# A change to a kernel

A Trainium2 kernel in Tile. Each change is traced through the code before it is run; then its result is given, and at the end why.

## The inputs

From the reference program:

~~~python
D_MODEL = 1024
BATCH = 1
SEQ = 1024
DEPTH = 1
EPS = 1e-6
POOL_WINDOWS = (2, 4, 8, 16)
N_POOL_GROUPS = len(POOL_WINDOWS)
POOL_WIDTH = D_MODEL // 2
POOL_GC = POOL_WIDTH // N_POOL_GROUPS
HEAD_DIM = 64
N_Q_HEADS = (D_MODEL // 2) // HEAD_DIM
N_KV_HEADS = 2
GROUP = N_Q_HEADS // N_KV_HEADS
ATTN_WIDTH = N_Q_HEADS * HEAD_DIM
KV_WIDTH = N_KV_HEADS * HEAD_DIM
WINDOW = 128
BLOCK = 128
NEG_INF = -1e30
ROPE_THETA = 500000.0
ROT_DIM = HEAD_DIM // 4
N_BRANCHES = 2
GATE_WIDTH = N_BRANCHES * D_MODEL
IN_SPLITS = (POOL_WIDTH, POOL_WIDTH + ATTN_WIDTH, POOL_WIDTH + ATTN_WIDTH + KV_WIDTH,
             POOL_WIDTH + ATTN_WIDTH + 2 * KV_WIDTH)
IN_WIDTH = POOL_WIDTH + ATTN_WIDTH + 2 * KV_WIDTH + GATE_WIDTH
D_FF = 4 * D_MODEL
kernel_name = "hybrid_pool_swa_sink_gated_block"
_drawn_inputs = setup_inputs
def setup_inputs(seed: int = 0) -> dict:
    key = jax.random.key(seed)
    ks = jax.random.split(key, 16)
    nrm = jax.random.normal
    f32 = jnp.float32
    def gain(k):
        return 1.0 + 0.1 * nrm(k, (DEPTH, D_MODEL), f32)
    return {
        "x": nrm(ks[0], (BATCH, SEQ, D_MODEL), f32),
        "g_mix_pre": gain(ks[1]),
        "w_in": nrm(ks[2], (DEPTH, D_MODEL, IN_WIDTH), f32) * D_MODEL ** -0.5,
        "b_in": 0.02 * nrm(ks[3], (DEPTH, IN_WIDTH), f32),
        "w_pool": nrm(ks[4], (DEPTH, N_POOL_GROUPS, POOL_GC, POOL_GC), f32) * POOL_GC ** -0.5,
        "pool_scale": 1.0 + 0.1 * nrm(ks[5], (DEPTH, POOL_WIDTH), f32),
        "attn_sinks": 0.5 * nrm(ks[6], (DEPTH, N_Q_HEADS), f32),
        "w_branch_pool": nrm(ks[7], (DEPTH, POOL_WIDTH, D_MODEL), f32) * POOL_WIDTH ** -0.5,
        "w_branch_attn": nrm(ks[8], (DEPTH, ATTN_WIDTH, D_MODEL), f32) * ATTN_WIDTH ** -0.5,
        "w_out": nrm(ks[9], (DEPTH, D_MODEL, D_MODEL), f32) * D_MODEL ** -0.5,
        "g_mix_post": gain(ks[10]),
        "g_mlp_pre": gain(ks[11]),
        "w_up": nrm(ks[12], (DEPTH, D_MODEL, D_FF), f32) * D_MODEL ** -0.5,
        "w_down": nrm(ks[13], (DEPTH, D_FF, D_MODEL), f32) * D_FF ** -0.5,
        "g_mlp_post": gain(ks[14]),
    }
def setup_inputs(seed=0):
    import zlib
    import numpy as np
    out = dict(_drawn_inputs(seed))
    spreads = {}
    factors = {'b_in': 3.3, 'attn_sinks': 8.0}
    for name, (base, spread) in spreads.items():
        noise = np.random.default_rng([zlib.crc32(name.encode()), seed]).standard_normal(out[name].shape)
        drawn = base * np.exp(spread * noise) if base else spread * noise
        out[name] = __import__('jax').numpy.asarray(drawn.astype(out[name].dtype))
    for name, factor in factors.items():
        out[name] = (out[name] * factor).astype(out[name].dtype)
    return out
~~~

## The kernel

This version passes the check below. Parts that the changes do not touch are left out, as marked.

~~~python
import numpy as np
from contextlib import ExitStack
import concourse.bass as bass
import concourse.tile as tile
from concourse import mybir
from concourse._compat import with_exitstack
F32 = mybir.dt.float32
F32R = mybir.dt.float32r
AF = mybir.ActivationFunctionType
ALU = mybir.AluOpType
AX = mybir.AxisListType
P = 128
S = 1024
D = 1024
NT = S // P
NK = D // P
# ... lines 17 to 26 left out
PASSES = ((0, 0), (0, 1), (1, 0))
# ... lines 28 to 40 left out
def block_kernel(ctx: ExitStack, tc, xt, x, consts, vecs, sinks, b_qkv, g_post, g_mlp, g_mlp_post,
# ... lines 42 to 45 left out
    bcp = ctx.enter_context(tc.tile_pool(name="bcp", bufs=2))
    st = ctx.enter_context(tc.tile_pool(name="st", bufs=3))
    wp = ctx.enter_context(tc.tile_pool(name="wp", bufs=6))
# ... lines 49 to 51 left out
    z_dram, y_dram, u_dram = (spill[i:j] for i, j in ((0, 16), (16, 20), (20, 24)))
    cnt = [0]
    def nm(s):
        cnt[0] += 1
        return f"{s}_{cnt[0]}"
    def stage(shape):
        return st.tile([P] + shape, F32, tag="st", name=nm("st"))
    def wslot(shape):
        return wp.tile([P] + shape, F32R, tag="wh", name=nm("wh"))
    yp_pool = tc.tile_pool(name="yy", bufs=4, side="right")
    yy = yp_pool.__enter__()
    ga_ = ctx.enter_context(tc.tile_pool(name="ga", bufs=6))
    ap_pool = tc.tile_pool(name="ap", bufs=1)
    ap_ = ap_pool.__enter__()
    def at(tag, bufs, shape, dt=F32):
        return ap_.tile([P] + shape, dt, tag=tag, name=nm(tag), bufs=bufs)
    def bank(tag, shape=None):
        return psum["pool"].tile([P] + (shape or [512]), F32, tag=tag, name=nm(tag), bufs=psum["bufs"][tag])
    def small(n=8, tag="sm"):
        return sp.tile([P, n], F32, tag=tag, name=nm(tag))
    def flat(t):
        return t.rearrange("p a b -> p (a b)")
    def f32(ap):
        return ap.bitcast(F32)
    def split(hi, lo, src, eng=dve, first=None):
        if first is None:
            act.copy(hi, src)
        else:
            first.tensor_copy(hi, src)
        eng.tensor_tensor(lo, src, f32(hi), ALU.subtract)
# ... lines 82 to 139 left out
    xpool = tc.tile_pool(name="xp", bufs=16, side="right", reuse_waits="tile")
    xp = xpool.__enter__()
# ... lines 142 to 144 left out
        for j, (xh, h) in enumerate(PASSES):
# ... lines 146 to 150 left out
        for j, (xh, h) in enumerate(PASSES):
# ... lines 152 to 170 left out
    for k in range(NK):
# ... lines 172 to 191 left out
        q = wslot([2, 512]) if k < 6 else ga_.tile([P, 2, 512], F32R, tag="ga", name=nm("wq"))
        if k % 2 == 0:
            wkv.append(ga_.tile([P, 2, 2, 256], F32R, tag="ga", name=nm("wkv")))
# ... lines 195 to 254 left out
    def post_qkv(n):
# ... lines 256 to 262 left out
        split(qt[:, 0, :], qt[:, 1, :], bt)
        ks = slice(n * P, (n + 1) * P)
        split(khi[:, ks], klo[:, ks], bk[:, :P])
        qts[n] = qt
        vf = at("vf", 3, [2, HD])
# ... lines 268 to 270 left out
        if n:
            dv = at("df", 1, [2, HD])
            pool.tensor_tensor(dv, vf, vfs.pop(n - 1), ALU.subtract)
# ... lines 274 to 281 left out
    def score(n, g):
# ... lines 283 to 285 left out
        if g == 0:
            scores[n] = at("s8", 3, [2, 4, P])
        s4 = scores[n][:, :, 2 * g:2 * g + 2, :]
        sb = bank("sc", [2, 2, 256])
        for i in range(2):
            m = 2 * g + i
            for j, (qx, kx) in enumerate(((0, klo), (1, khi), (0, khi))):
                for kv in range(2):
                    r = slice(kv * HD, (kv + 1) * HD)
                    pe.matmul(sb[:, kv, i, :nk], qt[r, qx, m * P:(m + 1) * P], kx[r, k0:k0 + nk],
                              start=j == 0, stop=j == 2)
        act.copy(s4, sb[:, :, :, nk - P:nk])
        prev[n, g] = s4, sb[:, :, :, :P] if n else wide(neg)
    prev, soft = {}, {}
    def score_prev(n, g):
        s4, other = prev.pop((n, g))
        dve.copy_predicated(s4, wide(from_prev), other)
# ... lines 303 to 315 left out
    def softmax_scale(n):
        s8, nmx, es, den = soft.pop(n)
# ... lines 318 to 321 left out
    def attend_t(n):
        s8 = scores.pop(n)
        pt = [at("s4", 4, [NH, P], F32R) for _ in range(2)]
# ... lines 325 to 328 left out
        split(*(flat(t) for t in pt), bs.rearrange("p a b k -> p (a b k)"))
        probs[n] = pt, None
    def attend_own(n):
        if n:
            pt = probs[n][0]
            pc = [at("s4", 4, [NH, P], F32R) for _ in range(2)]
# ... lines 335 to 338 left out
    def attend_v(n):
        pt, pc = probs.pop(n)
# ... lines 341 to 344 left out
        for j, (kv, v, p, ph) in enumerate(mms):
# ... lines 346 to 348 left out
        act.copy(flat(yt), flat(yb))
# ... lines 350 to 353 left out
    def attend_store(q, n, yt, kv, h, **how):
        q.dma_start(y_dram[:, kv * HD:(kv + 1) * HD, n * P:(n + 1) * P].rearrange("m p q -> p m q"),
                    yt[h * HD:(h + 1) * HD, kv, :].rearrange("p (m q) -> p m q", q=P), **how)
    def attend_sum(n):
        yt = halves.pop(n)
# ... lines 359 to 361 left out
    def make_rb():
        row = z_dram[0][0]
        nc.sync.dma_start(row.rearrange("(n p) -> p n", p=P), r1)
        nc.sync.dma_start(rb, row.unsqueeze(0).broadcast_to([P, S]))
    def load_w(src, shape):
        ws = stage(shape)
        nc.sync.dma_start(ws, src)
        hi, lo = wslot(shape), wslot(shape)
        split(hi, lo, ws)
        return hi, lo
    def mm_fm(bs, whi, wlo, rhs, nk):
        for k in range(nk):
            for th in range(2):
                for hl in range(2):
                    pe.matmul(bs[th], whi[:, k, :], rhs(k, hl, th), start=k == 0 and hl == 0, stop=False)
            for th in range(2):
                pe.matmul(bs[th], wlo[:, k, :], rhs(k, 0, th), start=False, stop=k == nk - 1)
    def xr(k, hl, th):
        return xs_[k][th][:, hl, :]
    OPERAND = {1: "B11", 2: "B21", 3: "B22", 4: "T4", 5: "T1", 6: "T2", 7: "T3"}
    class Pairs:
        def __init__(self, src, big, result, close_first, close0, close1, close_third):
# ... lines 384 to 387 left out
            self.X = {n: [None] * 4 for n in OPERAND.values()}
            self.raw, self.w, self.sums, self.f0, self.b1 = {}, {}, {}, {}, {}
        def load(self, f, t=None):
            t = stage([NK, P]) if t is None else t
            nc.sync.dma_start(t, self.src[f])
            self.raw[f] = t
        def operand(self, p, i):
            r0, r1_ = self.raw[2 * p], self.raw.get(2 * p + 1)
            if i in (5, 6, 3):
                if p not in self.sums:
                    self.sums[p] = ga_.tile([P, 2, 4, P], F32, tag="ga", name=nm("ws"))
                    dve.tensor_tensor(self.sums[p][:, 0], r1_[:, :4], r1_[:, 4:], ALU.add)
                src, s2 = self.sums[p][:, 0], self.sums[p][:, 1]
                if i == 6:
                    dve.tensor_tensor(s2, src, r0[:, :4], ALU.subtract)
                    src = s2
                elif i == 3:
                    src = r0[:, 4:]
                    dve.tensor_tensor(src, src, s2, ALU.subtract)
            elif i == 7:
                src = r0[:, :4]
                dve.tensor_tensor(src, r0[:, :4], r1_[:, :4], ALU.subtract)
            else:
                src = r0[:, :4] if i == 1 else r0[:, 4:] if i == 2 else r1_[:, 4:]
            t = self.big([2, 4, P]) if i in (5, 6, 7) and p else wslot([2, 4, P])
            split(t[:, 0], t[:, 1], src)
            self.w[p, i] = t[:, 0], t[:, 1]
        def both(self, p, i, j, src, tile_):
            hi, lo = tile_([2, 4, P]), tile_([2, 4, P])
            split(hi, lo, src)
            self.w[p, i], self.w[p, j] = (hi[:, 0], lo[:, 0]), (hi[:, 1], lo[:, 1])
        def sums56(self, p):
            r0, r1_ = self.raw[2 * p], self.raw[2 * p + 1]
            t = self.sums[p] = ga_.tile([P, 2, 4, P], F32, tag="ga", name=nm("ws"))
            dve.tensor_tensor(t[:, 0], r1_[:, :4], r1_[:, 4:], ALU.add)
            dve.tensor_tensor(t[:, 1], t[:, 0], r0[:, :4], ALU.subtract)
        def sums37(self, p):
            r0, r1_ = self.raw[2 * p], self.raw[2 * p + 1]
            dve.tensor_tensor(r0[:, 4:], r0[:, 4:], self.sums[p][:, 1], ALU.subtract)
            dve.tensor_tensor(r0[:, :4], r0[:, :4], r1_[:, :4], ALU.subtract)
        def split56(self, p, tile_):
            self.both(p, 5, 6, self.sums.pop(p), tile_)
        def split37(self, p, tile_):
            self.both(p, 7, 3, self.raw[2 * p].rearrange("p (a k) n -> p a k n", a=2), tile_)
        def prepare(self, p):
            self.load(2 * p)
            self.operand(p, 1)
            self.operand(p, 2)
        def mm(self, b, p, i, kts=range(4), after=False):
            w, xo = self.w[p, i], self.X[OPERAND[i]]
            for kt in kts:
                for j, (wh, xh) in enumerate(PASSES):
                    x_ = xo[kt][xh] if isinstance(xo[kt], tuple) else xo[kt][:, xh, :]
                    pe.matmul(b, w[wh][:, kt, :], x_, start=not after and kt == 0 and j == 0,
                              stop=kt == 3 and j == 2, skip_group_check=after)
        def m1(self, p, b, f=None, chain=None):
# ... lines 444 to 446 left out
            if chain is None:
                act.copy(self.f0[p][:, 512:], b)
            else:
                self.start(p, chain, b)
        def start(self, p, b, src=None):
            act.copy(b, self.f0[p][:, 512:] if src is None else src)
            self.chain[p] = b
        def m6(self, p):
            b = self.chain[p]
            self.mm(b, p, 6, after=True)
            act.copy(self.f0[p][:, 512:], b)
# ... lines 458 to 460 left out
        def m7(self, p, f1):
            b = self.chain[p]
            self.mm(b, p, 7, after=True)
            act.copy(f1[:, 512:], b)
            dve.tensor_tensor(f1[:, 512:], f1[:, 512:], self.fifth[p], ALU.add)
            self.f1[p] = f1
        def m4(self, p):
            b = self.chain.pop(p)
            self.mm(b, p, 4, after=True)
            self.close_third(2 * p + 1, self.f1.pop(p), b)
        def m3(self, p):
            f0, b = self.f0.pop(p), self.fifth.pop(p)
            u2 = f0[:, 512:]
            self.mm(b, p, 3, after=True)
            dve.tensor_tensor(u2, u2, b, ALU.add)
            self.close0(2 * p, f0)
        def m2(self, p):
            b = self.b1.pop(p)
            self.mm(b, p, 2, after=True)
            self.close_first(self.f0[p][:, :512], b)
        def rest(self, p, f1, b6, b7, b5, done=(), then=None, b4=None):
            f0 = self.f0.pop(p)
# ... lines 483 to 497 left out
            if b4 is None:
                self.mm(b7, p, 4, after=True)
# ... lines 500 to 504 left out
            self.mm(b5, p, 3, after=True)
# ... lines 506 to 509 left out
    def flush(todo):
        while todo:
            todo.pop(0)()
    def ar(shape):
        return ga_.tile([P] + shape, F32R, tag="ga", name=nm("ar"))
    def half(p, i):
        if i == 1:
            gt.f0[p] = ga_.tile([P, S], F32, tag="ga", name=nm("f0"))
        f, b = gt.f0[p], bank("mm")
        for kt in range(4):
            gt.mm(b, p, i, (kt,))
            if kt == 1:
                for th in range(2):
                    if hurry[0]:
                        due[th].append(lambda th=th: flush(between[th]))
                    else:
                        flush(between[th])
            yield 3 * 0.227
        act.copy(f[:, 512:] if i == 1 else f[:, :512], b)
        if i == 2:
            nc.sync.dma_start(f_spill(p), gt.f0.pop(p))
    def load_wb(gi):
        ws = stage([D])
        nc.sync.dma_start(ws, w_bp[gi])
        def parts():
            hi, lo = wb[gi] = wslot([D]), wslot([D])
            sc = vec[:, V_PS + gi:V_PS + gi + 1]
            act.activation(hi, ws, AF.Identity, scale=sc)
            dve.scalar_tensor_tensor(lo, ws, sc, f32(hi), ALU.mult, ALU.subtract)
        (lazy if gi > 1 else between[0]).append(parts)
    def wb_mm(gi):
        whi, wlo = wb[gi]
        t = ga_.tile([P, D], F32, tag="ga", name=nm("wt"))
        bs = [bank("mm") for _ in range(2)]
        for dj, b in enumerate(bs):
            if dj:
                yield 3 * 0.227
            for j, (ph, w) in enumerate(((0, whi), (1, whi), (0, wlo))):
                pe.matmul(b, wpts[0][:, ph, gi, :], w[:, dj * 512:(dj + 1) * 512], start=j == 0, stop=j == 2)
        for dj, b in enumerate(bs):
            act.copy(t[:, dj * 512:(dj + 1) * 512], b)
# ... lines 551 to 556 left out
    def others():
        for n in range(4, NT):
            bq[n] = bank("mm")
            for k in range(NK):
                mm_q(n, k, bq[n])
                if n == NT - 1 and k == 3:
                    flush(between[0])
                    flush(between[1])
                if k == NK - 1:
                    pre_q(n)
                yield 3 * 0.227
            if n == 5:
                gt.load(2 * spilled[0])
                between[0].append(lambda: gt.operand(spilled[0], 1))
            bkv[n] = bank("mm", [1, 256])
            for k in range(NK):
                mm_kv(n, k)
                if k == NK - 1:
# ... lines 575 to 577 left out
        gt.load(2 * spilled[1])
        steps = [(p, i) for p in spilled + (6, 7) for i in (1, 2)]
        for j, (p, i) in enumerate(steps[:16]):
            if j == 0:
                between[0].append(lambda: gt.operand(*steps[1]))
                between[0].append(lambda: gt.operand(*steps[2]))
            between[0].append(lambda j=j: gt.operand(*steps[j + 3]))
            if i == 1:
                gt.load(2 * steps[j + 4][0])
# ... lines 587 to 602 left out
            owed[0] -= c
    chains = {}
    def chain_start(gi):
        f = chains[gi][0]
        act.activation(f, f, AF.Identity, bias=vec[:, V_BU + gi:V_BU + gi + 1])
        nc.sync.dma_start(u_dram[gi], f)
        chains[gi] = f, 1
    def chain_steps(gis):
        for gi in gis:
            f, step = chains[gi]
            if gi % 2 == 0:
                t = g32([S])
            elif 2 * step < WINDOWS[gi]:
# ... lines 616 to 623 stand in the diff
        u = pool_raw[gi] = yy.tile([P, S], F32, tag="y", name=nm("d"))
        nc.sync.dma_start(u, u_dram[gi])
    def pool_diff(gi):
        w, (src, step), u = WINDOWS[gi], chains.pop(gi), pool_raw[gi]
        dve.scalar_tensor_tensor(u[:, w - 1:], src[:, w - 1:], 1.0 / w, u[:, w - 1:], ALU.mult, ALU.subtract)
        dve.tensor_tensor(src[:, :w - 1], src[:, :w - 1], cst[:, C_CNT:C_CNT + w - 1], ALU.mult)
        dve.tensor_tensor(u[:, :w - 1], src[:, :w - 1], u[:, :w - 1], ALU.subtract)
    def pool_split(gi):
        ysp[gi] = [flat(yp_tile([2, 512])) for _ in range(2)]
        split(*ysp[gi], pool_raw.pop(gi))
    def gate_first(f, b):
        act.copy(f, b)
    def gate_close(m, f):
        gate_finish(m, f)
    def gate_finish(m, f):
# ... lines 639 to 641 left out
        else:
            gate_sigmoid(m, f)
    def gate_sigmoid(m, f):
        act.activation(f, f, AF.Sigmoid, bias=vec[:, V_BG + m:V_BG + m + 1])
        nc.scalar.dma_start(z_dram[m], f)
    def gate_close_third(m, f, b):
        act.copy(f[:, :512], b)
        gate_close(m, f)
    def gate_result():
        return flat(yy.tile([P, 2, 512], F32, tag="y", name=nm("z")))
    gt = Pairs([w_g[i] for i in range(16)] + [w_u[i] for i in range(4)], ar, gate_result, gate_first, gate_close,
               gate_close, gate_close_third)
    raw_x = {}
    def load_x(kt, place):
        for k in (kt, 4 + kt):
            t = place()
            nc.sync.dma_start(t, xt[k])
            raw_x.setdefault(kt, []).append(t)
# ... lines 660 to 662 left out
    def sum_gate(kt):
        gb = vec[:, V_G + 4 + kt:V_G + 5 + kt]
        a0, a1, b0, b1 = (t[:, th * 512:(th + 1) * 512] for t in raw_x[kt] for th in range(2))
        dve.tensor_tensor(a0, a1, a0, ALU.subtract)
        dve.scalar_tensor_tensor(a1, b1, gb, a1, ALU.mult, ALU.subtract)
        dve.scalar_tensor_tensor(b1, b1, gb, a0, ALU.mult, ALU.subtract)
        dve.scalar_tensor_tensor(b0, b0, gb, b1, ALU.mult, ALU.subtract)
    def split_gate(kt, place):
        for names, src in zip((("T1", "T3"), ("T4", "T2")), raw_x.pop(kt)):
            hi, lo = place(), place()
            split(flat(hi), flat(lo), src)
            for i, n in enumerate(names):
                gt.X[n][kt] = hi[:, i, :], lo[:, i, :]
    for kt in range(4):
        for n, (k, th) in (("B11", (kt, 0)), ("B21", (4 + kt, 0)), ("B22", (4 + kt, 1))):
            gt.X[n][kt] = xs_[k][th]
    LOW, HIGH = range(4), range(4, 8)
    with tc.manual_schedule(engines={mybir.EngineType.PE, mybir.EngineType.DVE, mybir.EngineType.Activation}):
        rsqrt(r1, ssq[:, :NT], NT)
# ... lines 682 to 713 left out
        wps = stage([4, P])
        nc.sync.dma_start(wps, w_pool)
        wpt = yy.tile([P, 2, 4, P], F32R, tag="y", name="wpt")
        split(wpt[:, 0], wpt[:, 1], wps)
        wpts.append(wpt)
        fill(3.7)
        for n in range(NT):
# ... lines 721 to 723 left out
            if n + 1 < NT:
# ... lines 725 to 734 left out
            else:
                fill(4.0)
                split_gate(0, lambda: xp.tile([P, 2, 512], F32R, tag="x", name=nm("T")))
# ... lines 738 to 741 left out
            flush(due[0])
            flush(due[1])
            hurry[0] = n < NT - 3
            fill(1.2 if n < NT - 1 else 0.0)
            hurry[0] = False
            if n + 2 < NT:
                score_all(n + 2)
                score_prev(n + 2, 0)
                score_prev(n + 2, 1)
            flush(due[1])
            fill({5: 2.0, 6: 2.6, 7: 0.0}.get(n, 0.6))
            if n + 3 < NT:
                post_qkv(n + 3)
# ... lines 755 to 760 stand in the diff
                softmax_max(n + 2)
            if n:
                attend_sum(n - 1)
        gt.sums56(8)
        gt.sums37(8)
        fill(1e3)
        flush(between[0])
        flush(between[1])
        gt.operand(7, 2)
        gt.load(18)
        attend_sum(NT - 1)
    ap_pool.__exit__(None, None, None)
    psa_pool.__exit__(None, None, None)
    psum["pool"] = ctx.enter_context(tc.tile_pool(name="ps", bufs=4, space=bass.MemoryType.PSUM,
                                                reuse_waits="tile"))
    psum["bufs"] = {"at": 4, "mm": 4}
    gp_pool = tc.tile_pool(name="gp", bufs=17, reuse_waits="tile")
    gp = gp_pool.__enter__()
    def g32(shape):
        return gp.tile([P] + shape, F32, tag="g", name=nm("g"))
    def gr(shape):
        return gp.tile([P] + shape, F32R, tag="g", name=nm("gr"))
    def g_place():
        return g32([S])
    def load_f0(p):
        f = gt.f0[p] = ga_.tile([P, S], F32, tag="ga", name=nm("f0")) if 1 <= p <= 7 else g32([S])
        nc.sync.dma_start(f, f_spill(p))
        if p not in (6, 7):
            nc.gpsimd.dma_start(f[:, :512], f_spill(p)[:, 512:], accum_op=ALU.add)
    def xp_tile(shape):
        return xp.tile([P] + shape, F32R, tag="x", name=nm("wx"))
    def load_pair_of(p):
        gt.load(2 * p)
# ... lines 794 to 800 stand in the diff
        gt.split37(8, wslot)
        gt.split56(8, wslot)
        gt.m1(7, bank("mm"), ga_.tile([P, S], F32, tag="ga", name=nm("f0")))
        gt.sums56(9)
        gt.sums37(9)
        for p in (6, 7):
# ... lines 807 to 813 stand in the diff
        gt.split56(9, ar)
        held = g32([2, 512])
        b3 = {p: bank("at") for p in (8, 9)}
        gt.mm(b3[8], 8, 3)
        act.copy(held[:, 0, :], b3[8])
        gt.operand(9, 4)
        gt.mm(b3[9], 9, 3)
        act.copy(held[:, 1, :], b3[9])
        split_gate(1, lambda: gr([2, 512]))
        load_x(3, lambda: flat(yy.tile([P, 2, 512], F32, tag="y", name=nm("xr"))))
        scale_gate(2)
        act.activation(warm, r1[:, :1], AF.Sigmoid)
        late_banks = {(p, i): bank(t) for p, i, t in ((8, 6, "mm"), (8, 7, "mm"), (8, 5, "at"), (8, 4, "at"),
                                                      (9, 6, "mm"), (9, 7, "mm"), (9, 5, "at"), (9, 4, "at"))}
        load_f0(8)
        load_f0(9)
        for kt in range(4):
            for (p, i), b in late_banks.items():
# ... lines 832 to 839 left out
            if kt == 1:
                gt.sums56(0)
                gt.sums37(0)
                gt.split56(0, xp_tile)
                gt.split37(0, xp_tile)
    f1s = {}
    def early_sums(p):
        f1 = f1s[p] = gate_result()
        u2, v7 = gt.f0[p][:, 512:], f1[:, :512]
        b6, b7, b5, b4 = (late_banks[p, i] for i in (6, 7, 5, 4))
        dve.tensor_tensor(u2, u2, b6, ALU.add)
        if p == 8:
            gt.start(0, bank("mm"))
        dve.tensor_tensor(v7, u2, b7, ALU.add)
        dve.tensor_tensor(f1[:, 512:], v7, b5, ALU.add)
        dve.tensor_tensor(u2, u2, b5, ALU.add)
        dve.tensor_tensor(v7, v7, b4, ALU.add)
    def early_third(p):
# ... lines 858 to 876 stand in the diff
              mybir.EngineType.Pool}
    V, U = slice(512, 1024), slice(0, 512)
    with tc.manual_schedule(engines=MANUAL):
        load_f0(1)
        load_pair_of(1)
        early_sums(8)
        gt.sums56(1)
        gt.sums37(1)
        gt.mm(gt.chain[0], 0, 6, after=True)
        act.copy(gt.f0[0][:, V], gt.chain[0])
        gt.split56(1, xp_tile)
        gt.m5(0, bank("at"))
        early_sums(9)
        gt.operand(0, 4)
        gt.start(1, bank("mm"))
        gt.mm(gt.chain[0], 0, 7, after=True)
        gt.split37(1, wslot)
        gate_finish(17, f1s.pop(8))
        for p in range(1, 7):
            load_f0(p + 1)
            load_pair_of(p + 1)
            if p == 5:
                for o in ORDER:
                    attn_load(*o)
            chain_steps(STEPS.get(p, ()))
            b, c, e = gt.chain[p - 1], gt.chain[p], gt.fifth.pop(p - 1)
            f0, f1 = gt.f0.pop(p - 1), gate_result()
            act.copy(f1[:, V], b)
            dve.tensor_tensor(f1[:, V], f1[:, V], e, ALU.add)
            gt.mm(c, p, 6, after=True)
            gt.sums56(p + 1)
            gt.sums37(p + 1)
            act.copy(gt.f0[p][:, V], c)
            if p in STARTS:
                chain_start(STARTS[p])
            gt.split56(p + 1, xp_tile if p < 6 else ar)
            gt.mm(b, p - 1, 4, after=True)
            act.copy(f1[:, U], b)
            dve.tensor_tensor(f1, f1, rb, ALU.mult)
            gt.operand(p, 4)
            gt.mm(e, p - 1, 3, after=True)
            if p < 6:
                gt.start(p + 1, bank("mm"))
            dve.tensor_tensor(f0[:, V], f0[:, V], e, ALU.add)
            gate_sigmoid(2 * p - 1, f1)
            dve.tensor_tensor(f0, f0, rb, ALU.mult)
            gt.split37(p + 1, wslot)
            gate_sigmoid(2 * p - 2, f0)
            gt.m5(p, bank("at"))
            gt.mm(c, p, 7, after=True)
            if p == 1:
# ... lines 928 to 966 stand in the diff
        gate_sigmoid(13, f1)
# ... lines 968 to 1017 stand in the diff
    gm = snk
    def parts(hi, lo):
        return hi, lo
    def flip(dst, src):
        act.activation(dst, src, AF.Identity, scale=-1.0)
    def split_half(tile_, src):
        t = tile_([2, 512])
        split(t[:, 0, :], t[:, 1, :], src)
        return t[:, 0, :], t[:, 1, :]
    def merged(m):
        zp = zm[m]
        first, second = zp[:, :512], zp[:, 512:]
        if m < 4:
            if m % 2 == 0:
                s3raw.append(ga_.tile([P, 2, 512], F32, tag="ga", name=nm("s3")))
            Am["A11"][m] = split_half(gr, first)
            dve.tensor_tensor(s3raw[m // 2][:, m % 2, :], first, second, ALU.subtract)
        else:
            k = m - 4
            s2, s1 = zm[k][:, :512], zm[k][:, 512:]
            Am["A12"][k] = split_half(ar, first)
            dve.tensor_tensor(s1, second, s1, ALU.subtract)
            dve.tensor_tensor(s2, s2, s1, ALU.add)
    def sum4(k):
        first = zm[4 + k][:, :512]
        dve.tensor_tensor(first, zm[k][:, :512], first, ALU.subtract)
    def wo_rows(c, h, j):
        return w_o[4 * h + 2 * c:4 * h + 2 * c + 2].rearrange("k p n -> p k n")[:, :, 512 * j:512 * j + 512]
    def wo_split(name, c, src, tile_):
        hi, lo = tile_(name + "h"), tile_(name + "l")
        split(hi, lo, flat(src))
        Wm.setdefault(name, [None] * 4)
        for i in range(2):
            Wm[name][2 * c + i] = hi[:, i * 512:(i + 1) * 512], lo[:, i * 512:(i + 1) * 512]
    def wo_raw(name, c, tile_):
        h, j = {"B11": (0, 0), "B12": (0, 1), "B21": (1, 0), "B22": (1, 1)}[name]
        t = tile_([2, 512])
        nc.sync.dma_start(t, wo_rows(c, h, j))
        return t
    def wo_add(t, name, c):
        h, j = {"B11": (0, 0), "B12": (0, 1), "B21": (1, 0), "B22": (1, 1)}[name]
        nc.gpsimd.dma_start(t, wo_rows(c, h, j), accum_op=ALU.add)
    def wo_early(name):
        return yy.tile([P, D], F32R, tag="y", name=nm(name))
    def wraw(shape):
        return wp.tile([P] + shape, F32, tag="wh", name=nm("qr"))
    nc.sync.dma_start(gm, g_mlp.rearrange("(k p) -> p k", p=P))
    gate_of, wraw_of, w_of, bs_of = {}, {}, {}, {}
    def bp_load(m):
        wraw_of[m] = stage([4, P])
        nc.sync.dma_start(wraw_of[m], wbp_dram[m])
    def bp_split(m):
        w_of[m] = wslot([4, P]), wslot([4, P])
        split(*w_of[m], wraw_of.pop(m))
    def bp_mul(m):
        zp = gate_of.pop(m)
        for th in range(2):
            sl = slice(th * 512, (th + 1) * 512)
            dve.tensor_tensor(zp[:, sl], zp[:, sl], bs_of[m][th], ALU.mult)
        dve.tensor_tensor(zp, zp, za[m], ALU.add)
        zm.append(zp)
    b11 = {}
    with tc.manual_schedule(engines=MANUAL):
        q1 = [wo_raw("B11", c, wraw) for c in range(2)]
        for c in range(2):
            wo_add(q1[c], "B12", c)
        bp_load(0)
        gate_of[0] = gate_load(0)
        bp_split(0)
        bp_load(1)
        for m in range(8):
            if m < 7:
                gate_of[m + 1] = gate_load(m + 1)
            if m < 6:
# ... lines 1092 to 1101 stand in the diff
                merged(m - 1)
            if m in (4, 5):
                b11[m - 4] = wo_raw("B11", m - 4, stage)
            if m in (5, 6):
                wo_split("B11", m - 5, b11[m - 5], wo_early)
    xpool.__exit__(None, None, None)
    xqpool = tc.tile_pool(name="xq", bufs=4, side="right", reuse_waits="tile")
    xq = xqpool.__enter__()
    opool = tc.tile_pool(name="wo", bufs=12, side="right", reuse_waits="tile")
    wo = opool.__enter__()
    def wo_tile(name):
        return wo.tile([P, D], F32R, tag="wo", name=nm(name))
    gpost_b = bcast(g_post, D)
    junk_b = bcp.tile([P, D], F32, tag="bc", name="junk_b")
    b21 = [wo_raw("B21", c, stage) for c in range(2)]
    def mean_sq(src_halves, junk_halves):
        a = small(2, "sq")
# ... lines 1119 to 1127 left out
    hs = [None] * NT
    ct, sq2 = [None] * NT, [None] * NT
    def wo_mm(bs, a, w, after=False):
        for t in range(4):
            for k in range(4):
                for j, (ah, wh) in enumerate(PASSES):
                    pe.matmul(bs[t], Am[a][k][ah][:, t * P:(t + 1) * P], Wm[w][k][wh],
                              start=not after and k == 0 and j == 0, stop=k == 3 and j == 2, skip_group_check=after)
            yield t
    osq = sp.tile([P, 2, NT], F32, tag="osq", name="osq", bufs=1)
    nsq = sp.tile([P, NT], F32, tag="nsq", name="nsq", bufs=1)
    orr = sp.tile([P, NT], F32, tag="orr", name="orr", bufs=1)
    ort = sp.tile([P, 7, NT], F32, tag="ort", name="ort", bufs=1)
# ... lines 1141 to 1156 left out
    def load_res(n):
        xres[n] = g32([D])
# ... lines 1159 to 1161 left out
    def out_add(n):
        dve.scalar_tensor_tensor(ct[n], xres.pop(n), r1[:, n:n + 1], ct[n], ALU.mult, ALU.add)
# ... lines 1164 to 1166 left out
    def tr_block(th, k):
        b = bank("at", [4, P])
        for i in range(4):
            pe.transpose(b[:, i, :], hs[4 * th + i][:, k * P:(k + 1) * P], ident)
        return flat(b)
    def build_first(kt, h):
        if h == 0:
            raw[kt] = g32([2, 512])
# ... lines 1175 to 1179 left out
        dve.scalar_tensor_tensor(t[:, 1, :], b, g, f32(t[:, 0, :]), ALU.mult, ALU.subtract)
        X["B21" if h else "B11"][kt] = t
    def tr_second(kt):
        return tr_block(1, kt), tr_block(1, 4 + kt)
    def build_second(kt, b12, b22):
        tmp = ga_.tile([P, 2, 512], F32, tag="ga", name=nm("tt"))
        r11, r21 = raw[kt][:, 0, :], raw[kt][:, 1, :]
        t3, t2 = tmp[:, 0, :], tmp[:, 1, :]
        g1, g2 = gm[:, kt:kt + 1], gm[:, 4 + kt:5 + kt]
        act.activation(t3, b12, AF.Identity, scale=g1)
        dve.scalar_tensor_tensor(r11, b12, g1, r11, ALU.mult, ALU.subtract)
        dve.scalar_tensor_tensor(t2, b22, g2, r11, ALU.mult, ALU.subtract)
        dve.scalar_tensor_tensor(t3, b22, g2, t3, ALU.mult, ALU.subtract)
        t = ar([2, 512])
        act.activation(t[:, 0, :], b22, AF.Identity, scale=g2)
        dve.scalar_tensor_tensor(t[:, 1, :], b22, g2, f32(t[:, 0, :]), ALU.mult, ALU.subtract)
        X["B22"][kt] = t
        both_splits("T3", "T2", kt, tmp)
        dve.tensor_tensor(r21, r21, t2, ALU.subtract)
    def both_splits(n1, n2, kt, src):
        hi, lo = (yy.tile([P, 2, 512], F32R, tag="y", name=nm(n1)) if kt == 0 else
                  fp.tile([P, 2, 512], F32R, tag="T", name=nm(n1)) for _ in range(2))
        split(flat(hi), flat(lo), flat(src))
        for i, n in enumerate((n1, n2)):
            X[n][kt] = hi[:, i, :], lo[:, i, :]
    def build_last(kt):
        both_splits("T1", "T4", kt, raw[kt])
# ... lines 1207 to 1209 left out
    def up_close0(m, f):
        act.activation(f[:, 512:], f[:, 512:], AF.Relu)
        act.activation(f, f, AF.Square)
        def store():
            g = f_odd.pop(m + 1)
            t = g32([2, 512])
            s4 = (g32([S]) if m < 2 * NF0 else bcp.tile([P, S], F32, tag="bc", name=nm("s4")))[:, :512]
            dve.tensor_tensor(t[:, 0, :], f[:, 512:], g[:, 512:], ALU.add)
            dve.tensor_tensor(t[:, 1, :], t[:, 0, :], f[:, :512], ALU.subtract)
            dve.tensor_tensor(f[:, 512:], f[:, :512], f[:, 512:], ALU.subtract)
            dve.tensor_tensor(s4, g[:, :512], t[:, 1, :], ALU.subtract)
# ... lines 1221 to 1224 left out
            q.dma_start(fd[:, 6, :], s4)
        stores.append(store)
    stores = []
    def flush():
        while stores:
            stores.pop()()
# ... lines 1231 to 1241 left out
    def up_big(shape):
        return xq.tile([P] + shape, F32R, tag="x1", name=nm("wx"))
    up = Pairs(w_up, up_big, lambda: g32([S]), up_close_first, up_close0, up_close1, up_close_third)
    X = up.X
    with tc.manual_schedule(engines=MANUAL):
        bp_mul(7)
        bm = [bank("mm") for _ in range(4)]
        merged(7)
        q3 = [wo_raw("B12", c, wraw) for c in range(2)]
        for c in range(2):
            wo_add(q3[c], "B22", c)
        for t in wo_mm(bm, "A11", "B11"):
            if t == 0:
                wo_split("B21", 0, b21[0], wo_tile)
            elif t == 1:
                wo_split("B21", 1, b21[1], wo_tile)
            else:
                wo_split("Q1", t - 2, q1[t - 2], wo_tile)
                wo_add(q1[t - 2], "B22", t - 2)
            ct[4 + t] = xq.tile([P, D], F32, tag="x1", name=nm("c2"))
            act.copy(ct[4 + t][:, :512], bm[t])
        flip(gpost_b[:, 512:], gpost_b[:, 512:])
        def s12(k):
            hi, lo = gr([D]), gr([D])
            split(hi, lo, zm[k])
            Am["S2"][k] = hi[:, :512], lo[:, :512]
            Am["S1"][k] = hi[:, 512:], lo[:, 512:]
        b22 = [wo_raw("B22", c, stage) for c in range(2)]
        for k in range(4):
            s12(k)
        up.load(0)
        for t in wo_mm(bm, "A12", "B21", True):
            ct[t] = yy.tile([P, D], F32, tag="y", name=nm("c1"))
            act.copy(ct[t][:, :512], bm[t])
            sum4(t)
        for c in range(2):
            wo_split("B22", c, b22[c], wo_tile)
        ba = [bank("at") for _ in range(4)]
        for t in wo_mm(ba, "S1", "Q1"):
            act.copy(ct[4 + t][:, 512:], ba[t])
            Am["A22"][t] = split_half(ar, zm[4 + t][:, 512:])
            if t < 2:
                wo_split("Q2", t, q1[t], wo_tile)
                wo_add(q1[t], "B21", t)
# ... lines 1286 to 1290 left out
        up.load(2)
        bm = [bank("mm") for _ in range(4)]
        for t in wo_mm(bm, "S2", "Q2"):
            u = ct[4 + t]
            dve.tensor_tensor(u[:, :512], u[:, :512], bm[t], ALU.subtract)
# ... lines 1296 to 1300 left out
    p01, p23, p45, p67 = slice(0, 2), slice(2, 4), slice(4, 6), slice(6, 8)
    CORE = {mybir.EngineType.PE, mybir.EngineType.DVE, mybir.EngineType.Activation}
    with tc.manual_schedule(engines={mybir.EngineType.PE}):
        for n in range(4):
            load_res(n)
        for t in wo_mm(ba, "S4", "B22", True):
            dve.tensor_tensor(ct[t][:, 512:], ct[4 + t][:, :512], ba[t], ALU.add)
            out_sq(t, 1)
            if t < 2:
                wo_split("Q4", t, q1[t], wo_tile)
# ... lines 1311 to 1321 left out
        up.load(4)
        bm = [bank("mm") for _ in range(4)]
# ... lines 1324 to 1359 left out
    B_OF = {"B11": (0, 0), "B12": (0, 1), "B21": (1, 0), "B22": (1, 1)}
# ... lines 1361 to 1369 left out
    def m1_late(p):
        up.m1(p, bank("mm"), bcp.tile([P, S], F32, tag="bc", name=nm("f0")) if p < 6 else None)
# ... lines 1372 to 1374 left out
    with tc.manual_schedule(engines={mybir.EngineType.PE}):
# ... lines 1376 to 1381 left out
        up.load(6)
        up.load(8)
        up.load(10)
# ... lines 1385 to 1394 left out
        up.load(0)
        up.load(1)
        up.load(12)
# ... lines 1398 to 1415 left out
        for kt in range(4):
# ... lines 1417 to 1424 left out
        for kt in range(1, 4):
            first_kt(kt)
    def load_pair(p):
        up.load(2 * p)
        up.load(2 * p + 1, g32([NK, P]))
    load_pair(1)
    up.rest(0, ga_.tile([P, S], F32, tag="ga", name="f1_first"), b6, b7, bank("at"), done=(6, 7),
            b4=bank("mm"))
    for p in range(1, NP):
# ... lines 1434 to 1437 left out
        if p == NP - 1:
            for s_, (ft, wt) in ((0, (stage([2, 512]), stage([2, 512]))), (1, (stage([2, 512]), g32([2, 512]))),
                                 (2, (g32([2, 512]), g32([2, 512])))):
                nc.sync.dma_start(ft, f_block(A_OF[1], s_))
                nc.sync.dma_start(wt, w_block("B11", s_))
                early_raw[s_] = ft, wt
            fo = wslot([2, 512]), wslot([2, 512])
            split(*fo, early_raw[0][0])
            wo_ = gr([2, 512]), gr([2, 512])
            split(*wo_, early_raw[0][1])
# ... lines 1448 to 1450 left out
        if last:
            up.m1(p, bank("at"))
# ... lines 1453 to 1455 left out
        else:
            up.m1(p, bank("at"), chain=bank("mm"))
# ... lines 1458 to 1514 left out
                dve.tensor_tensor(wt, res["B12", s_], wt, ALU.subtract)
# ... lines 1516 to 1522 left out
                dve.tensor_tensor(wt, res["B22", s_], wt, ALU.subtract)
            elif i == 7:
                wt = res["B12", s_]
                dve.tensor_tensor(wt, res["B22", s_], wt, ALU.subtract)
            else:
                wt = streamed("B21", s_)
                dve.tensor_tensor(wt, wt, res["B11", s_], ALU.subtract)
# ... lines 1530 to 1537 left out
    def down_mm(i, s_, bs, after, order, last=(NS - 1, 1)):
        for s2, k2, t in order:
# ... lines 1540 to 1545 left out
        squared.append(act.activation(junk, v, AF.Square, scale=ROOT_D, accum_out=sq[:, dj, n:n + 1]))
# ... lines 1547 to 1578 left out
    def last_tile(i, n, b, order):
# ... lines 1580 to 1603 left out
        xo = flat(xf[n])
# ... lines 1605 to 1731 left out
def kernel(**inputs):
# ... lines 1733 to 1736 left out
    for name, arr in _layout(inputs):
        arrays[f"in_{name}_dram"] = np.ascontiguousarray(arr)
        args.append(nc.dram_tensor(f"in_{name}_dram", arr.shape, F32, kind="ExternalInput").ap())
    x1 = nc.dram_tensor("x1_dram", (NT, P, D), F32, kind="Internal").ap()
    spill = nc.dram_tensor("spill_dram", (24, P, S), F32, kind="Internal").ap()
# ... lines 1742 to 1748 left out
~~~

## The check

Each version is built for the chip and then run in the instruction-level simulator with its race detector on. The run must end, and the outputs must be finite and agree with the reference within bounds. A version can fail by a data race, a semaphore race, a deadlock, NaN or inf, wrong values, a read of memory that it has not written, or a refusal by the build. The simulator fills memory that was never written with NaN and refuses most reads of bytes that still belong to an earlier tile. Tile gives a tile its slot at its first write; tiles of one tag take their slots in the order in which the code first writes them, while other ready work may be reordered; a deadlock over slots is found when the kernel is built.

## Change 1, to the kernel above

~~~diff
--- before.py
+++ after.py
@@ -616,8 +616,8 @@
                 t = ga_.tile([P, S], F32, tag="ga", name=nm("t"))
             else:
                 t = gate_result()
-            dve.tensor_tensor(t[:, step:], f[:, step:], f[:, :S - step], ALU.add)
-            dve.tensor_copy(t[:, :step], f[:, :step])
+            pool.tensor_tensor(t[:, step:], f[:, step:], f[:, :S - step], ALU.add)
+            pool.tensor_copy(t[:, :step], f[:, :step])
             chains[gi] = t, 2 * step
     pool_raw = {}
     def pool_load(gi):
@@ -755,6 +755,8 @@
             if n == 4:
                 load_x(0, lambda: at("qkv", 3, [S]))
                 gt.load(16, at("qkv", 3, [NK, P]))
+            if n == NT - 1:
+                gt.load(19, ga_.tile([P, NK, P], F32, tag="ga", name=nm("r19")))
             if n == 6:
                 gt.load(17, yy.tile([P, NK, P], F32, tag="y", name="r17"))
             if n + 2 < NT:
@@ -794,7 +796,6 @@
         gt.load(2 * p + 1, xp.tile([P, NK, P], F32, tag="x", name=nm("r1")) if p < 6 and p % 2 == 0 else g32([NK, P]))
     with tc.manual_schedule(engines={mybir.EngineType.PE, mybir.EngineType.DVE, mybir.EngineType.Activation,
                                      mybir.EngineType.SP}):
-        gt.load(19, g32([NK, P]))
         load_x(1, lambda: flat(yy.tile([P, 2, 512], F32, tag="y", name=nm("xr"))))
         load_x(2, g_place)
         gt.m1(6, bank("mm"), ga_.tile([P, S], F32, tag="ga", name=nm("f0")))
@@ -807,7 +808,7 @@
             gt.m2(p)
             nc.sync.dma_start(f_spill(p), gt.f0.pop(p))
             if p == 6:
-                gt.split37(9, ar)
+                gt.split37(9, xp_tile)
                 scale_gate(1)
         gt.operand(8, 4)
         sum_gate(1)
@@ -858,19 +859,24 @@
         f0 = gt.f0[p]
         dve.tensor_tensor(f0[:, 512:], f0[:, 512:], held[:, p - 8, :], ALU.add)
         gate_close(2 * p, gt.f0.pop(p))
-    asp = [[None, None], [None, None]]
-    attn_raw = {}
+    attn_raw, attn = {}, {}
     def attn_load(th, kh):
         t = attn_raw[th, kh] = xp.tile([P, 2, 512], F32R, tag="x", name=nm("yalo"))
         nc.sync.dma_start(f32(t), y_dram[2 * kh:2 * kh + 2, :, th * 512:(th + 1) * 512].rearrange("m p q -> p m q"))
-    def attn_hi(th, kh):
-        hi, lo = xp.tile([P, 2, 512], F32R, tag="x", name=nm("yahi")), attn_raw[th, kh]
-        act.copy(hi, f32(lo))
-        asp[th][kh] = (hi, lo)
-    def attn_lo(th, kh):
-        hi, lo = asp[th][kh]
-        dve.tensor_tensor(lo, f32(lo), f32(hi), ALU.subtract)
-    ORDER = ((0, 0), (1, 0), (0, 1), (1, 1))
+    def attn_block(name, o, tile_):
+        attn[name] = hi, lo = tile_([2, 512]), tile_([2, 512])
+        split(flat(hi), flat(lo), flat(f32(attn_raw[o])))
+    def attn_sum(dst, a, b):
+        d, a, b = (flat(f32(attn_raw[o])) for o in (dst, a, b))
+        pool.tensor_tensor(d, a, b, ALU.subtract)
+    def attn_sum_block(name, o):
+        lo = attn_raw.pop(o)
+        attn[name] = hi, _ = xp.tile([P, 2, 512], F32R, tag="x", name=nm("yahi")), lo
+        act.copy(flat(hi), flat(f32(lo)))
+        dve.tensor_tensor(flat(lo), flat(f32(lo)), flat(f32(hi)), ALU.subtract)
+    ORDER = ((0, 0), (1, 0), (1, 1), (0, 1))
+    def yp_tile(shape):
+        return xp.tile([P] + shape, F32R, tag="x", name=nm("yp"))
     STARTS, STEPS = {1: 1, 2: 3, 3: 0, 4: 2}, {3: (1, 1), 4: (0, 3), 5: (3, 3, 3), 6: (2, 2)}
     ysp = {}
     MANUAL = {mybir.EngineType.PE, mybir.EngineType.DVE, mybir.EngineType.Activation,
@@ -928,39 +934,96 @@
                 gate_finish(19, f1s.pop(9))
             if p in (2, 3):
                 early_third(p + 6)
+            if p == 6:
+                attn_block("B11", (0, 0), yp_tile)
+                attn_sum((0, 0), (1, 0), (0, 0))
+                attn_sum((1, 0), (1, 1), (1, 0))
     def gate_load(m):
         t = g32([S])
         nc.sync.dma_start(t, z_dram[m])
         return t
-    def yp_tile(shape):
-        return xp.tile([P] + shape, F32R, tag="x", name=nm("yp"))
-    za, ba_raw, ba_gate, ba_w, ba_bs = [], {}, {}, {}, {}
-    def ba_load(m):
-        ba_gate[m] = gate_load(8 + m)
-        ba_raw[m] = stage([4, P])
-        nc.sync.dma_start(ba_raw[m], w_ba[m])
-    def ba_split(m):
-        ba_w[m] = wslot([4, P]), wslot([4, P])
-        split(*ba_w[m], ba_raw.pop(m))
-    def ba_mul(m):
-        z = ba_gate.pop(m)
-        for th, b in enumerate(ba_bs.pop(m)):
-            sl = slice(th * 512, (th + 1) * 512)
-            dve.tensor_tensor(z[:, sl], z[:, sl], b, ALU.mult)
-        za.append(z)
+    za, ba_raw, ba_sums, ba_w, ba_z = [], {}, {}, {}, {}
+    ba_first, ba_chain, ba_fifth, ba_f = {}, {}, {}, {}
+    def ba_load(p):
+        t = ba_raw[p] = stage([NK, P])
+        nc.sync.dma_start(t[:, :4], w_ba[2 * p])
+        for i in range(2):
+            nc.sync.dma_start(t[:, 4 + 2 * i:6 + 2 * i], w_ba[2 * p + 1][:, 2 - 2 * i:4 - 2 * i])
+    def ba_gates(p):
+        ba_z[p] = gate_load(8 + 2 * p), gate_load(9 + 2 * p)
+        za.extend(ba_z[p])
+    def ba_sum(p):
+        t, q = ba_raw[p], stage([NK, P])
+        a11, a12, a22, a21 = (t[:, 2 * i:2 * i + 2] for i in range(4))
+        s1, s2, s3, s4 = (q[:, 2 * i:2 * i + 2] for i in range(4))
+        pool.tensor_tensor(s1, a21, a22, ALU.add)
+        pool.tensor_tensor(s2, s1, a11, ALU.subtract)
+        pool.tensor_tensor(s3, a12, s2, ALU.subtract)
+        pool.tensor_tensor(s4, a11, a21, ALU.subtract)
+        ba_sums[p] = q
+    def ba_put(p, items, hi, lo):
+        for j, i in enumerate(items):
+            ba_w[p, i] = tuple(t[:, 2 * j:2 * j + 2] for t in (hi, lo))
+    def ba_split(p):
+        hi, lo = wslot([6, P]), wslot([6, P])
+        split(flat(hi), flat(lo), flat(ba_raw[p][:, :6]))
+        ba_put(p, (1, 2, 4), hi, lo)
+    def ba_split_sums(p):
+        hi, lo = wslot([NK, P]), wslot([NK, P])
+        split(flat(hi), flat(lo), flat(ba_sums.pop(p)))
+        ba_put(p, (5, 6, 3, 7), hi, lo)
+    def ba_mm(b, p, i, after=False):
+        w, xo = ba_w.pop((p, i)), attn[OPERAND[i]]
+        for kt in range(2):
+            for j, (wh, xh) in enumerate(PASSES):
+                pe.matmul(b, w[wh][:, kt, :], xo[xh][:, kt, :], start=not after and kt == 0 and j == 0,
+                          stop=kt == 1 and j == 2, skip_group_check=after)
+    def ba_m1(p):
+        ba_first[p], ba_chain[p] = bank("at"), bank("mm")
+        ba_mm(ba_first[p], p, 1)
+        act.copy(ba_chain[p], ba_first[p])
+    def ba_m2(p):
+        b, z = ba_first.pop(p), ba_z[p][0]
+        ba_mm(b, p, 2, after=True)
+        dve.tensor_tensor(z[:, U], z[:, U], b, ALU.mult)
+    def ba_m6(p):
+        ba_f[p] = ga_.tile([P, S], F32, tag="ga", name=nm("fv"))
+        ba_mm(ba_chain[p], p, 6, after=True)
+        act.copy(ba_f[p][:, U], ba_chain[p])
+    def ba_m5(p):
+        ba_fifth[p] = bank("at")
+        ba_mm(ba_fifth[p], p, 5)
+    def ba_m7(p):
+        f, z = ba_f[p][:, V], ba_z[p][1]
+        ba_mm(ba_chain[p], p, 7, after=True)
+        act.copy(f, ba_chain[p])
+        dve.tensor_tensor(f, f, ba_fifth[p], ALU.add)
+        dve.tensor_tensor(z[:, V], z[:, V], f, ALU.mult)
+    def ba_m4(p):
+        b, z = ba_chain.pop(p), ba_z[p][1]
+        ba_mm(b, p, 4, after=True)
+        dve.tensor_tensor(z[:, U], z[:, U], b, ALU.mult)
+    def ba_m3(p):
+        b, z, f = ba_fifth.pop(p), ba_z[p][0], ba_f.pop(p)[:, U]
+        ba_mm(b, p, 3, after=True)
+        dve.tensor_tensor(f, f, b, ALU.add)
+        dve.tensor_tensor(z[:, V], z[:, V], f, ALU.mult)
     with tc.manual_schedule(engines=MANUAL):
         c, e, f0 = gt.chain.pop(6), gt.fifth.pop(6), gt.f0.pop(6)
         f1, g0, g1 = gate_result(), gt.f0.pop(7), gate_result()
         u2, b6 = g0[:, V], bank("at")
         gt.mm(b6, 7, 6)
         chain_steps((2,))
+        ba_load(0)
+        ba_load(1)
+        ba_sum(0)
         act.copy(f1[:, V], c)
         dve.tensor_tensor(f1[:, V], f1[:, V], e, ALU.add)
         gt.operand(7, 4)
         gt.mm(c, 6, 4, after=True)
         dve.tensor_tensor(u2, u2, b6, ALU.add)
-        attn_hi(*ORDER[0])
-        attn_lo(*ORDER[0])
+        attn_block("B22", (1, 1), ar)
+        attn_sum((1, 1), (1, 1), (0, 0))
         act.copy(f1[:, U], c)
         gt.mm(e, 6, 3, after=True)
         dve.tensor_tensor(f1, f1, rb, ALU.mult)
@@ -968,50 +1031,63 @@
         b7, b5 = bank("mm"), bank("at")
         gt.mm(b7, 7, 7)
         dve.tensor_tensor(f0[:, V], f0[:, V], e, ALU.add)
-        ba_load(0)
-        ba_load(1)
-        ba_split(0)
-        attn_hi(*ORDER[1])
+        ba_gates(0)
+        attn_block("B21", (0, 1), yp_tile)
+        attn_sum((0, 1), (0, 1), (1, 1))
         dve.tensor_tensor(f0, f0, rb, ALU.mult)
         gate_sigmoid(12, f0)
-        attn_hi(*ORDER[2])
+        ba_split(0)
         gt.mm(b5, 7, 5)
         dve.tensor_tensor(g1[:, V], u2, b7, ALU.add)
-        attn_lo(*ORDER[1])
+        ba_split_sums(0)
         gt.mm(b7, 7, 4, after=True)
         dve.tensor_tensor(g1[:, V], g1[:, V], b5, ALU.add)
-        attn_lo(*ORDER[2])
-        attn_hi(*ORDER[3])
-        ba_split(1)
-        attn_lo(*ORDER[3])
+        attn_sum_block("T1", (0, 0))
+        attn_sum_block("T3", (1, 0))
         gt.mm(b5, 7, 3, after=True)
         dve.tensor_tensor(g1[:, U], u2, b7, ALU.add)
+        attn_sum_block("T2", (1, 1))
         dve.tensor_tensor(g1, g1, rb, ALU.mult)
-        gate_sigmoid(15, g1)
-        ba_load(2)
         POOLS = (1, 0, 3, 2)
-        pool_load(POOLS[0])
-        pool_load(POOLS[1])
-        for m in range(8):
-            if m < 5:
-                ba_load(m + 3)
-            ba_bs[m] = bank("mm"), bank("mm")
-            mm_fm(ba_bs[m], *ba_w[m], lambda k, hl, th: asp[th][k // 2][hl][:, k % 2, :], 4)
-            if m:
-                ba_mul(m - 1)
-            else:
+        for p in range(4):
+            if p < 3:
+                ba_gates(p + 1)
+                ba_sum(p + 1)
+            if p < 2:
+                ba_load(p + 2)
+            ba_m1(p)
+            if p:
+                ba_m4(p - 1)
+            ba_m2(p)
+            if p:
+                ba_m3(p - 1)
+            if p == 0:
+                gate_sigmoid(15, g1)
+                attn_sum_block("T4", (0, 1))
                 dve.tensor_tensor(u2, u2, b5, ALU.add)
                 dve.tensor_tensor(g0, g0, rb, ALU.mult)
-            if m < 6:
-                ba_split(m + 2)
-            if m == 0:
+            if p < 2:
+                pool_load(POOLS[2 * p])
+                pool_load(POOLS[2 * p + 1])
+            ba_m6(p)
+            if p == 0:
                 gate_sigmoid(14, g0)
-            if 1 < m < 6:
-                pool_split(POOLS[m - 2])
-            if 0 < m < 5:
-                pool_diff(POOLS[m - 1])
-            if 0 < m < 3:
-                pool_load(POOLS[m + 1])
+            if p < 3:
+                ba_split(p + 1)
+            ba_m5(p)
+            ba_m7(p)
+            if p < 3:
+                ba_split_sums(p + 1)
+            if p == 0:
+                pool_diff(POOLS[0])
+            if p in (1, 2):
+                pool_split(POOLS[p - 1])
+                pool_diff(POOLS[p])
+            if p == 2:
+                pool_diff(POOLS[3])
+            if p == 3:
+                pool_split(POOLS[2])
+                pool_split(POOLS[3])
     zm, s3raw = [], []
     Am = {n: [None] * 4 for n in ("A11", "A12", "A22", "S1", "S2", "S3", "S4")}
     Wm = {}
@@ -1092,10 +1168,11 @@
                 bp_load(m + 2)
             bs_of[m] = bank("mm"), bank("mm")
             mm_fm(bs_of[m], *w_of[m], lambda k, hl, th: ysp[k][hl][:, th * 512:(th + 1) * 512], 4)
-            if m:
+            if m == 0:
+                ba_m4(3)
+                ba_m3(3)
+            else:
                 bp_mul(m - 1)
-            else:
-                ba_mul(7)
             if m < 7:
                 bp_split(m + 1)
             if m:
~~~

### Trace

1. The diff, hunk by hunk.
 - `chain_steps`: the add and the copy move from DVE to Pool, on tiles of "ga", "y" or "g".
 - `n == NT - 1`: raw 19 is loaded into a "ga" slot in the first block; the "g" load in the second block goes.
 - `split37(9, ...)`: two tiles move from "ga" to "x".
 - `attn_*`: four raw "x" tiles become B11, B22, B21, T1 to T4; Pool does the subtractions.
 - End of `p == 6`: B11 split and two Pool sums.
 - `ba_*`: eight plain products become four 7-product pairs; tags "st", "wh", "ga", "g", PSUM "at" and "mm".
 - The block before the loop and the loop itself are reordered; `pool_load/diff/split` move.
 - Last block, `m == 0`: `ba_m4(3)` and `ba_m3(3)` replace `ba_mul(7)`.

2. Is Pool legal in `chain_steps`? `t` and `f` are SBUF tiles (ga, y, g), not PSUM. The Trainium skill bars GpSimd from PSUM only, and each core keeps its own 16 partitions in elementwise work. `ba_sum` and `attn_sum` also name only SBUF tiles. Closed.

3. Raw 19 in "ga" (6 slots). It lives from n = 7 until `gt.operand(9, 4)`. In the second block the worst set is r19, f0 of 6, f0 of 7, ws9 and the two of `split56(9, ar)`: 6. ws8 ends at `gt.split56(8, wslot)`. Raw 19 is written under `self.raw[19]` before `sums56(9)` reads it. Closed on the printed lines.

4. "x" (16 slots). The second block starts with 12 gate operands plus 4 of `split_gate(0)`. After `gt.m1(7)` the four B11 tiles go, so `split37(9, xp_tile)` fits (14); `m2(7)` frees four B21 tiles. At p = 5 the count is 4 + 4 + 4 raw + 2 + 2 = 16. At the end of p = 6, after `m5(6)`: 12, plus B11 = 14. B21 makes 16. `attn_sum_block("T1")` comes after `gt.mm(b7, 7, 4)`, the last use of the four old T tiles, so 12 + 2. With B22 gone and T2, T4 added: 12. `pool_split` at p = 1 and 2 reaches 16; at p = 3, ten tiles (B11, B21, T1, T2, T3) are past their last use before the last four. Closed.

5. Algebra. (th, kh) = (0,0) is B11, (1,0) B12, (1,1) B22, (0,1) B21. The sums give T1 = B12 − B11, T3 = B22 − B12, T2 = B22 − T1, T4 = B21 − T2. `ba_load` puts w_ba[2p+1][2:4] at 4:6 and [0:2] at 6:8, matching `a11, a12, a22, a21`. S1 = A21+A22, S2 = S1−A11, S3 = A12−S2, S4 = A11−A21. Items (1, 2, 4) are a11, a12, a22; (5, 6, 3, 7) are s1 to s4. C11 = M1+M2, C12 = M1+M6+M5+M3, C21 = M1+M6+M7+M4, C22 = M1+M6+M7+M5, each written to its half of `z`. Right.

6. PSUM. `act.copy(ba_chain[p], ba_first[p])` seeds a bank and `after=True` adds to it. The Trainium skill says such an add happens only where the written bit is set. The "mm" banks last had full 512-column matmuls on 128 partitions (`late_banks`, `gt.mm`), so the bits are set. "at" holds at most b5, first, fifth; "mm" at the handover holds chain 3 and two of `bs_of[0]`, and `m4(3)` ends the chain before `bs_of[1]` is needed. No fault here.

7. "ga" later: f0 of 6 and 7, `split56(7, ar)` 2, B22 2 = 6; f0 of 6 and the pair go before `fv` of p = 0. "st" (3): raw0, raw1, q0; q1 and raw2 follow after `ba_split(0)` and `ba_split_sums(0)`. "y": at p = 1 the load of u_dram[2] waits for `pool_split(1)`, later in the code. That load is on sync, which `MANUAL` does not list, and DVE and Activation do not need it before that split, so it only waits.

8. "wh" (`bufs=6`). At `ba_split_sums(0)`: split37(7) 2, operand(7,4) 1, ba_split(0) 2, then 2 more = 7. Does it lock? The `lo` write on DVE waits for operand(7,4), which `gt.mm(b7, 7, 4)` ends. That PE instruction needs only `g1[:, V] = u2 + b7`, earlier on DVE. It proceeds; only a wait.

9. First loop trip: ba0 split 2, ba0 sums 2, ba1 split 2 = 6, and `ba_split_sums(1)` wants 2. They come free at `ba_m4(0)` on PE, behind `ba_m1(1)`. The matmuls of `ba_m1(1)` need ba1's split, already done, and `ba_m4(0)` needs the `act.copy` in `ba_m7(0)`, earlier on Activation. No cycle. Trip 1 (m4(1) behind m1(2)) and trip 2 (m4(2) behind m1(3)) go likewise.

10. The last trip, p = 3: `ba_m4(p - 1)` and `ba_m3(p - 1)` serve 2 only. Items 4 and 3 of p = 3 stay owed, so both pairs of "wh" tiles stay held: hi, lo of `ba_split(3)` (item 4) and hi, lo of `ba_split_sums(3)` (item 3). Four slots cross into the next block.

11. That block opens with `q1 = [wo_raw("B11", c, wraw) for c in range(2)]`, and `wraw` is `wp.tile(..., tag="wh")`: slots 5 and 6. q1 is read until `wo_split("Q1", ...)` and beyond, in a later block. Next `bp_split(0)` does `w_of[m] = wslot([4, P]), wslot([4, P])`: slots 7 and 8 of 6. Who can free two? Only `ba_m4(3)` or `ba_m3(3)`. On PE these come after `mm_fm(bs_of[m], *w_of[m], ...)` for m = 0, whose stationary operands are the very tiles of `bp_split(0)`.

12. Can the order give way? The block is under `tc.manual_schedule(engines=MANUAL)`, and PE is in `MANUAL`, so m4(3) cannot pass mm_fm. q1 is first written before the `bp_split` tiles of the same tag, so they cannot be taken first. The cycle: bp_split(0) waits for a slot, the slot for m4(3), m4(3) for mm_fm at m = 0, mm_fm for bp_split(0). Before the change `ba_mul(7)` was DVE work and its weights' last read, the m = 7 product, was over, so 2 + 2 + 2 = 6 fitted. The lines left out of this loop do not come between the printed `mm_fm` and `ba_m4(3)`.

13. Weighing: algebra, bits, "x", "ga", "st", "y" and the earlier "wh" overshoots close. The one fault is the slot cycle over "wh" at the start of the last block; it does not depend on timing. The forecast is a deadlock over slots, which the build should find.

Verdict before the run: it deadlocks (chance of passing: 5 in 100).

### Result

The version deadlocked.

~~~text
DeadlockException: Deadlock detected!
Tile st_579_3563 (needed by I-3564, InstDMACopy from kernel.py::1144) is waiting for a slot of tag 'st' of pool 'st' (bufs=3); all of that tag's slots are held by st_567_3502, st_571_3510, st_573_3514.
Tile wh_569_3506 (needed by I-3508, InstTensorCopy from kernel.py::78) is waiting for a slot of tag 'wh' of pool 'wp' (bufs=6); all of that tag's slots are held by qr_565_3496, qr_566_3498, wh_550_3395, wh_551_3396, wh_553_3415, wh_554_3416.
If the tiles on a line above must be live at the same time, raise bufs= for their tag or give some of them another tag.
  line 1822, in kernel: with tile.TileContext(nc) as tc:
~~~

## Trying a fix

Steps 10 to 12 found it: wh_569_3506 is the first `bp_split(0)` tile; qr_565_3496 and qr_566_3498 are q1; wh_550_3395, wh_551_3396, wh_553_3415 and wh_554_3416 are pair 3's weights. The st_579_3563 line follows, since `bp_split(0)` cannot free st_567_3502.

~~~diff
--- before.py
+++ after.py
@@ -1160,4 +1160,6 @@
         bp_load(0)
         gate_of[0] = gate_load(0)
+        ba_m4(3)
+        ba_m3(3)
         bp_split(0)
         bp_load(1)
@@ -1169,8 +1171,5 @@
             bs_of[m] = bank("mm"), bank("mm")
             mm_fm(bs_of[m], *w_of[m], lambda k, hl, th: ysp[k][hl][:, th * 512:(th + 1) * 512], 4)
-            if m == 0:
-                ba_m4(3)
-                ba_m3(3)
-            else:
+            if m:
                 bp_mul(m - 1)
             if m < 7:
~~~

Pair 3's products now precede `bp_split(0)` on every manual engine and need only operands already made, so its four "wh" slots come free. Then q1, weights 0 and weights 1 make six. Chain 3 also leaves "mm" before `bs_of[0]`, and "st" drains again through the splits. The gates are finished before `bp_mul(0)` reads `za[0]`. The remaining risk is a wrong value, a race or a later slot shortage that this deadlock hid. Chance of passing: 82 in 100.

The patched version was refused by the build.

~~~text
DOES NOT COMPILE: [INTERNAL_ERROR] [NCC_INLA001] Unhandled exception with message: === BIR verification failed ===
Reason: Instruction output is consumed by FP32r matmult I-3225 but is not rounded to FP32r
Instruction: I-3082
Opcode: TensorTensor
Instruction Source: (TensorTensor: I-3082)Source Kernel "kernel:"File "kernel.py",line 871
Output index: 0
Argument AP:
Access Pattern: [[1024,128],[1,1024]]
Offset: 0
Memory Location: {yalo_461_2815}@SB<0,172000>(128x4096)#Internal DebugInfo: <yalo_461_2815||[128, 2, 512]>
[cut]
~~~

### A second try, on top of the first

The slot deadlock is gone: the build now gets as far as a refusal that it hid. In the message, which is cut inside a stack listing, I-3082 is a TensorTensor at line 871 whose output is the whole of yalo_461_2815, 1024 elements on 128 partitions, and FP32r matmul I-3225 consumes that tile. `attn_load` declares it `F32R`. The change's `attn_sum` writes it through `f32(...)`, so unrounded; `attn_sum_block` then keeps the same tile as `lo`, which `ba_mm` reads. The later rounded write of `lo` does not satisfy the verifier. A repair can keep the raw values and sums in F32, since rounding them would lose the low part, and give matmuls separate rounded tiles. The printed `ba_sum` already does so: its sums lie in `stage` tiles, its halves in `wslot` tiles.

~~~diff
--- before.py
+++ after.py
@@ -862,17 +862,15 @@
     attn_raw, attn = {}, {}
     def attn_load(th, kh):
-        t = attn_raw[th, kh] = xp.tile([P, 2, 512], F32R, tag="x", name=nm("yalo"))
-        nc.sync.dma_start(f32(t), y_dram[2 * kh:2 * kh + 2, :, th * 512:(th + 1) * 512].rearrange("m p q -> p m q"))
+        t = attn_raw[th, kh] = xp.tile([P, 2, 512], F32, tag="x", name=nm("yalo"))
+        nc.sync.dma_start(t, y_dram[2 * kh:2 * kh + 2, :, th * 512:(th + 1) * 512].rearrange("m p q -> p m q"))
     def attn_block(name, o, tile_):
         attn[name] = hi, lo = tile_([2, 512]), tile_([2, 512])
-        split(flat(hi), flat(lo), flat(f32(attn_raw[o])))
+        split(flat(hi), flat(lo), flat(attn_raw[o]))
     def attn_sum(dst, a, b):
-        d, a, b = (flat(f32(attn_raw[o])) for o in (dst, a, b))
+        d, a, b = (flat(attn_raw[o]) for o in (dst, a, b))
         pool.tensor_tensor(d, a, b, ALU.subtract)
     def attn_sum_block(name, o):
-        lo = attn_raw.pop(o)
-        attn[name] = hi, _ = xp.tile([P, 2, 512], F32R, tag="x", name=nm("yahi")), lo
-        act.copy(flat(hi), flat(f32(lo)))
-        dve.tensor_tensor(flat(lo), flat(f32(lo)), flat(f32(hi)), ALU.subtract)
+        attn_block(name, o, yp_tile)
+        attn_raw.pop(o)
     ORDER = ((0, 0), (1, 0), (1, 1), (0, 1))
     def yp_tile(shape):
~~~

No matmul reads a `yalo` tile any more, and every attention operand is written whole by rounded writes from `split`, with unchanged values. The cost is one more "x" tile per sum block. Before T1 the count is 12; T1 and T3 bring at most 16 of 16. The two raw tiles then go, so T2 fits, and the four old B22 tiles leave room for T4. A wrong value, a race or another hidden refusal remains possible. Chance of passing: 80 in 100.

The patched version passed the check.

The pass confirms both cures together, not each hunk alone; the patched version was not run on a chip. The first cures the slot cycle, but gives up running pair 3's last products behind the m = 0 `mm_fm`. The second cures the rounding refusal for four more "x" tiles, one for each sum block and not all held at once; Pool keeps its subtractions. In the refused form too the last write of each `lo` before its matmuls was the rounded one, so the second patch meets the verifier's rule and mends no value. By count, writing `q1` after `ba_m3(3)` would also mend the cycle (4 + 2 = 6).

## Why change 1 failed

Slots go in the order of first writes within a tag, the stated rule of Tile. Under a manual PE order, a release that stands behind a matmul needing the waiting tile can never come, unless another slot of the tag comes free first.

In the kernel before change 1, `ba_mul(7)` is DVE work and the last `ba_w` products come earlier on PE, so no weights of the attention branch wait for a matmul in the next block.

The second fault has its own rule, from the build's verifier: a `tensor_tensor` write into a tile that an FP32r matmul consumes has to be rounded to FP32r, even where a rounded write of the same tile follows. Before the change the raw attention tiles met it. The DMA of `attn_load` put raw F32 bytes there, which that version passed with, and the one compute write, in `attn_lo`, had the `F32R` tile itself as output. The change put `attn_sum` between the two, with an F32 view as output.

On a chip. The build stops while the instructions are being ordered, so no program exists and nothing reaches a chip.

The trace in hindsight. The forecast of a deadlock over slots was right, and steps 10 to 12 decided it. Step 13 calls the slot cycle "The one fault", which the second build disproves: the refusal over `attn_sum` stood behind it. Step 2 looked at the same Pool writes for PSUM and partitions, and not for the dtype of the tile they write; step 5 followed their values alone.

Step 4 counts from "after `m5(6)`", whose body is left out, and step 12 speaks of left-out lines of the last loop, though the listing and the diff together print that loop whole. The pass of the patched version supports the space counts of steps 3, 6 (that of the handover apart) and 7, the waits of steps 8 and 9, the algebra of step 5 and the written bits of step 6. For "x" it supports the patched count, which has one more tile per sum block than that of step 4.

To carry over. When a change defers the last matmuls of one block into the next under a manual PE order, add up the deferred weights, the tiles the next block writes first and its first split against `bufs`, and check that the freeing matmul does not stand behind one that needs the waiting tile. When it adds a `tensor_tensor` write to a tile that a matmul reads as FP32r, check that the write is rounded too; keep sums that need full F32 in a tile of their own.
